# A change to a kernel

A Trainium2 kernel in raw Bass. Each change is traced through the code before it is run; then its result is given, and at the end why.

## The inputs

From the reference program:

~~~python
D_MODEL = 1024
BATCH = 1
SEQ = 256
DEPTH = 2
CHUNK = 64
HEAD_DIM = 64
SWA_HEADS = 8
SWA_KV_HEADS = 2
SWA_GROUP = SWA_HEADS // SWA_KV_HEADS
SWA_WINDOW = 128
SWA_WIN_CHUNKS = (SWA_WINDOW + CHUNK - 1) // CHUNK
RWKV_HEADS = 4
RWKV_W_RANK = 64
RWKV_A_RANK = 64
RWKV_G_RANK = 128
RWKV_GN_EPS = 64e-5
FOX_HEADS = 4
FOX_BLOCK = 128
DSA_HEADS = 4
IDX_HEADS = 4
IDX_DIM = 64
DSA_TOPK_MAX = 256
DSA_BLOCK = 128
D_FF = 2816
N_EXPERTS = 8
TOP_K = 2
D_FF_EXPERT = 1408
N_DENSE = (DEPTH + 1) // 2
N_MOE = DEPTH // 2
N_BRANCHES = 4
DN_ALPHA = (2 * DEPTH) ** 0.25
DN_BETA = (8 * DEPTH) ** -0.25
LN_EPS = 1e-5
ATTN_SCALE = HEAD_DIM ** -0.5
IDX_SCALE = IDX_DIM ** -0.5
IDX_W_SCALE = IDX_HEADS ** -0.5
SWA_Q = SWA_HEADS * HEAD_DIM
SWA_KV = SWA_KV_HEADS * HEAD_DIM
RWKV_W = RWKV_HEADS * HEAD_DIM
FOX_W = FOX_HEADS * HEAD_DIM
DSA_W = DSA_HEADS * HEAD_DIM
MIX_WIDTHS = (SWA_Q, RWKV_W, FOX_W, DSA_W)
MIX_WIDTH = SWA_Q + RWKV_W + FOX_W + DSA_W
D_IN = sum(IN_GROUPS)
def setup_inputs(seed=0):
    out = dict(first_inputs(seed))
    for name, value in second_inputs(seed + 1).items():
        if name != "x":
            out[name + "_2"] = value
    return out
def setup_inputs(seed=0):
    import zlib
    import numpy as np
    out = dict(_drawn_inputs(seed))
    spreads = {}
    factors = {'swa_sinks': 8.0,
     'rwkv_w_up': 7.309,
     'rwkv_a0': 6.648,
     'rwkv_k_k': 7.495,
     'rwkv_k_a': 3.299,
     'rwkv_gn_g': 4.112,
     'rwkv_gn_b': 6.802,
     'gate_bias': 3.128,
     'router_b': 3.87,
     'norm_mem_q_2': 8.0,
     'norm_mem_kv_2': 8.0,
     'ev_q_gain_2': 8.0,
     'ev_k_gain_2': 8.0,
     'ev_b_s_2': 4.086,
     'ev_ln_g_2': 5.612,
     'ev_ln_b_2': 8.0,
     'od_b_g_2': 8.0,
     'od_o_gain_2': 3.782,
     'xa_q_gain_2': 8.0,
     'xa_k_gain_2': 8.0}
    for name, (base, spread) in spreads.items():
        noise = np.random.default_rng([zlib.crc32(name.encode()), seed]).standard_normal(out[name].shape)
        drawn = base * np.exp(spread * noise) if base else spread * noise
        out[name] = jnp.asarray(drawn.astype(out[name].dtype))
    for name, factor in factors.items():
        out[name] = (out[name] * factor).astype(out[name].dtype)
    return out
~~~

## The kernel

This version passes the check below. Parts that the changes do not touch are left out, as marked.

~~~python
import numpy as np
import concourse.bass as bass
from concourse import mybir
from contextlib import ExitStack
P = 128
S = 256
NT = S // P
D = 1024
KT = D // P
HD = 64
DEPTH = 2
CH = 64
NCH = S // CH
DFF = 2816
FT = DFF // P
NEXP = 8
# ... lines 17 to 32 left out
NCOLS = 0
# ... lines 34 to 90 left out
def cols_units(n, jobs=1):
# ... lines 92 to 99 stand in the diff
GLA_COLS = [4, 5, 6, 7, 0, 1, 2, 3, 8, 9, 10, 11]
KMIX_COLS = [(512, 128), (2820, 64), (3204, 64)]
TOK_COLS = [(640, 128), (2304, 260), (2884, 64), (3268, 4)]
assert sum(n for _, n in TOK_COLS) == TM_COLS
# ... lines 104 to 108 left out
N_GATES = 16
# ... lines 110 to 113 left out
FFN_UNITS = [("up", 256, 1)] * FT + [("down", 2, 1)] * (FT // 2)
# ... lines 115 to 120 left out
DENSE = 3
# ... lines 122 to 124 left out
NBLK = NEXP - DENSE
# ... lines 126 to 132 stand in the diff
for _name, _units in STAGES:
    U0[_name] = len(PLACES)
    PLACES += _units
STAGE_END = {name: U0[name] + len(units) for name, units in STAGES}
def used_value(u):
    return sum(x[2] for x in PLACES[:u + 1] if x)
# ... lines 139 to 146 left out
def split_value(u):
    return sum(1 for x in PLACES[:u + 1] if x)
def following(u):
    return next((g for g in range(u + 1, len(PLACES)) if PLACES[g]), None)
def before(u, at):
    return next((g for g in range(u - 1, -1, -1) if at[g] == at[u]), None)
JOB0 = {name: used_value(U0[name] - 1) if U0[name] else 0 for name, _ in STAGES}
def attention_units():
    out = {}
    n = 0
    for stage, kinds in (("mix0", (("swa", 4), ("fox", 2), ("dsa", 2))), ("mix1", (("swa", 4), ("fox", 2), ("dsa", 2))),
                         ("ev", (("moba", 4),)), ("xa0", (("cross0", 4),)), ("xa1", (("cross1", 4),))):
        units = [(kind, h, t) for kind, heads in kinds for h in range(heads) for t in range(NT)]
        out[stage] = (n, units)
        n += len(units)
# ... lines 162 to 168 stand in the diff
for _name, _ in STAGES:
    ACT0[_name] = _n
# ... lines 171 to 186 left out
RAW_GATE = 4
# ... lines 188 to 196 left out
assert _n == PIECES * N_EVV
GLA_FILL = [4, 6, 8, 8, 10]
# ... lines 199 to 205 stand in the diff
MERGE_BANKS = (0, 1, 6, 7)
OT0 = {"mix0": 0, "mix1": 2, "ev": 4, "xa0": 8, "gla": 12, "xa1": 20}
# ... lines 208 to 210 left out
PASSES = ["ffn0", "mix1", "moe", "ln_moe", "ev", "xq0", "ffn1", "gla", "xq1", "ffn2"]
PASS_NO = {name: n for n, name in enumerate(PASSES)}
def pass_value(name, t):
# ... lines 214 to 222 stand in the diff
    fp32, i32 = mybir.dt.float32, mybir.dt.int32
# ... lines 224 to 226 left out
    with ctx:
        def sb(name, shape, dt=fp32):
            return ctx.enter_context(nc.sbuf_tensor(name, shape, dt))
        sems = {}
        def sem(name):
            if name not in sems:
                sems[name] = ctx.enter_context(nc.semaphore(name))
            return sems[name]
# ... lines 235 to 237 left out
        def sb(name, shape, dt=fp32, over=None, skip=0):
            n = int(np.prod(shape[1:]))
            if over is None:
                at[name] = place[0]
                place[0] += 4 * n
            else:
                at[name] = at[over] + 4 * skip
            return nc.alloc_sbuf_tensor_at(name, shape, dt, offset=at[name])
# ... lines 246 to 252 left out
        F = sb("F", [P, F_TILES, S])
# ... lines 254 to 276 left out
              (sb("MT1H", [P, KT, S], f32r, "WK"), sb("MT1L", [P, KT, S], f32r, "WK", 8 * S))]
# ... lines 278 to 283 stand in the diff
        PT = sb("PT", [P, 2, S])
        SELS = sb("SELS", [P, 2, NT, SLOTS], f32r, "SMX")
        SEL = sb("SEL", [P, NT, S])
# ... lines 287 to 293 left out
        TINY = sb("TINY", [P, 256])
# ... lines 295 to 301 left out
        def col(name, n=0):
            return COL[:, _AT[name] + n:_AT[name] + n + 1]
# ... lines 304 to 345 left out
        XN = wk(4096, 2048).rearrange("p (t n) -> p t n", t=NT)
# ... lines 347 to 359 left out
        MEM = OT[:, 0:8, :].rearrange("p (t x) n -> p t (x n)", t=NT)
        KTOK = MEM
# ... lines 362 to 386 left out
        def half(b):
            return bank[b][:, :].rearrange("p (h n) -> p h n", h=2)
# ... lines 389 to 395 left out
        def raw(u):
            n = RAW_AT[u]
            return part(RAW[:, n, :] if n < RING else XRAW[:, n - RING, :], u)
        def wlo(u):
            n = RAW_AT[u]
            return part(WL[:, n, :] if n < RING else XWL[:, n - RING, :], u)
        def whi(u):
            n = HIGH_AT[u]
            return part(WH[:, n, :] if n < HALF else XWH[:, n - HALF, :], u)
# ... lines 405 to 432 left out
        def _(sp):
# ... lines 434 to 444 left out
                sp.dma_start(COL[:, :], a["cols"]).then_inc(sem("params_in"), 16)
                sp.dma_start(SROW[:, :], a["srow"].partition_broadcast(P)).then_inc(sem("params_in"), 16)
                sp.dma_start(CST[:, P:NCONST], a["consts"][:, P:NCONST]).then_inc(sem("params_in"), 16)
            def free(u):
                if before(u, RAW_AT) is not None:
                    sp.wait_ge(sem("gemm_done"), used_value(before(u, RAW_AT)))
# ... lines 451 to 454 left out
            def cols(u, w, c0):
                n = PLACES[u][1]
                for k in (0, KT // 2):
                    put(u, raw(u)[:, k:k + KT // 2, :], tiled(w)[:, k:k + KT // 2, c0:c0 + n])
# ... lines 459 to 516 left out
                        sp.wait_ge(sem("gemm_done"), used_value(u0 + i) + RING * (r - 1))
# ... lines 518 to 534 left out
                        sp.wait_ge(sem("gemm_done"), used_value(U0["keys"] + N_KEYS - 1))
# ... lines 536 to 549 left out
            def simple(stage, parts, w_out, out_rows=(0, 2, 4, 6)):
                u = U0[stage]
                for w, blocks in parts:
                    for i in blocks:
                        free(u)
                        cols(u, w, 256 * i)
                        u += 1
                for r0 in out_rows:
                    free(u)
                    rows(u, tiled(w_out), r0)
                    u += 1
# ... lines 561 to 563 left out
            for j in range(N_KEYS):
                free(U0["keys"] + j)
                cols(U0["keys"] + j, a["xa_w_kv_2"][0], 256 * j)
            sp.wait_ge(sem("merge_taken"), 16 * DEPTH)
# ... lines 568 to 574 stand in the diff
                simple(f"xa{L}", [(a["xa_w_q_2"][L], range(4)), (a["xa_w_kv_2"][L], (6, 7))], a["xa_w_out_2"][L])
# ... lines 576 to 581 left out
        def _(pool):
# ... lines 583 to 596 left out
            for L in range(DEPTH):
# ... lines 598 to 615 left out
                if L == 0:
# ... lines 617 to 620 left out
                    for m in range(DEPTH):
                        pool.wait_ge(sem("mn_high"), m + 1)
                        pool.dma_start(saved[2 * m], MN[m][0][:, :, :]).then_inc(sem("mem_saved"), 16)
                        pool.wait_ge(sem("mn_low"), m + 1)
                        pool.dma_start(saved[2 * m + 1], MN[m][1][:, :, :]).then_inc(sem("mem_saved"), 16)
            pool.wait_ge(sem("mem_saved"), 80)
            pool.wait_ge(sem("merge_taken"), 16 * DEPTH)
            pool.dma_start(MKH[:, :, :], saved[0]).then_inc(sem("mt_back"), 16)
            pool.dma_start(MKL[:, :, :], saved[1]).then_inc(sem("mt_back"), 16)
# ... lines 630 to 633 left out
            pool.dma_start(INV, a["cols"][0:8, at:at + 1].rearrange("p a -> (p a)").partition_broadcast(P), allow_slow_non_contiguous=True)\
# ... lines 635 to 641 stand in the diff
            for dst, src in ((ROWS[:, 0:1024], a["ev_b_s_2"][0]), (ROWS[:, 1024:1536], a["ev_ln_g_2"][0]),
# ... lines 643 to 648 left out
            pool.wait_ge(sem("hidden_ready"), OPEN + H0["ffn1"] + FT)
            for w in range(2):
                pool.dma_start(MT[1][w][:, :, :], saved[2 + w]).then_inc(sem("mt_back"), 16)
        @block.tensor
        def _(pe):
# ... lines 654 to 661 left out
            def high_in(u, more=0):
                pe.wait_ge(sem("wh_ready"), split_value(u) + more)
            def low_in(u, more=0):
                pe.wait_ge(sem("wl_ready"), split_value(u) + more)
# ... lines 666 to 681 left out
                    pe.wait_ge(sem("proj_taken"), ACT0[stage] + i - 1)
# ... lines 683 to 697 left out
                last.then_inc(sem("gemm_done"), 1)
            def first_tok(stage, u, norm, src, free=None):
                def high(g, t):
                    for k in range(KT):
                        high_part(norm, t, k)
                        mm(half(g)[:, t, :], XTH[:, k, t * P:(t + 1) * P], whi(u + g)[:, k, :], start=(t == 0 and k == 0), stop=False,
                           skip_group_check=True)
                def low(g, t):
                    for k in range(KT):
                        low_part(norm, t, k)
                        mm(half(g)[:, t, :], XTL[:, k, t * P:(t + 1) * P], whi(u + g)[:, k, :], start=False, stop=False,
                           skip_group_check=True)
                def weight_low(g, t):
                    low_in(u + g)
                    for k in range(KT):
                        last = mm(half(g)[:, t, :], XTH[:, k, t * P:(t + 1) * P], wlo(u + g)[:, k, :], start=False, stop=(k == KT - 1),
                                  skip_group_check=True)
                    return last
                for g in range(2):
                    high_in(u + g)
                    if free is not None:
                        pe.wait_ge(*free)
                    else:
                        bank_free(stage, g)
                    high(g, 0)
                for g in range(2):
                    low(g, 0)
                weight_low(0, 0)
                transposed(norm, src, 1)
                weight_low(1, 0)
                high(0, 1)
                low(0, 1)
                weight_low(0, 1).then_inc(sem("gemm_done"), 1)
                high(1, 1)
                low(1, 1)
                weight_low(1, 1).then_inc(sem("gemm_done"), 1)
# ... lines 734 to 748 left out
                    last.then_inc(sem("gemm_done"), 1)
# ... lines 750 to 776 left out
                    last.then_inc(sem("gemm_done"), 1)
# ... lines 778 to 784 left out
            def tok(stage, u, i, free=None):
                high_in(u)
                if free is not None:
                    pe.wait_ge(*free)
                else:
                    bank_free(stage, i)
                for t in range(NT):
                    dst, tt = half(i % 2)[:, t, :], slice(t * P, (t + 1) * P)
# ... lines 793 to 795 left out
                    low_in(u)
                    for k in range(KT):
# ... lines 798 to 804 stand in the diff
                    if b0 == 0:
                        bank_free(stage, i)
                    for t in range(NT):
                        dst, tt = half(b0 + i % 2)[:, t, :], slice(t * P, (t + 1) * P)
# ... lines 809 to 813 left out
                        for k in range(KT):
                            last = mm(dst, MT[L][0][:, k, tt], wlo(u)[:, k, :], start=False, stop=(k == KT - 1))
                        if t == NT - 1:
# ... lines 817 to 823 stand in the diff
                            last = nc.tensor.transpose(half(K_BANKS[L][h])[:, e, t * P:(t + 1) * P],
                                                       (XN if L else KTOK)[:, t, h * S + e * P:h * S + (e + 1) * P], ident)
# ... lines 826 to 839 left out
                last.then_inc(sem("gemm_done"), 1)
# ... lines 841 to 850 left out
                last.then_inc(sem("gemm_done"), 1)
# ... lines 852 to 859 left out
            def last_pair(u, src, k0s, waits=None, opening=None):
                for t in range(NT):
                    for g in range(2):
# ... lines 863 to 873 left out
                        if t == 1:
                            last.then_inc(sem("gemm_done"), 1)
# ... lines 876 to 882 stand in the diff
                for t in range(NT):
                    for n, x in enumerate((MKH, MKL)):
                        for k in range(KT):
                            mm(dst[:, t, :], x[:, k, t * P:(t + 1) * P], whi(u)[:, k, :], start=(t == 0 and n == 0 and k == 0),
# ... lines 887 to 893 stand in the diff
                        last = mm(dst[:, t, :], MKH[:, k, t * P:(t + 1) * P], wlo(u)[:, k, :], start=False, stop=(k == KT - 1),
                                  skip_group_check=True)
                last.then_inc(sem("gemm_done"), 1)
# ... lines 897 to 903 left out
            def pair_scores(n, unit):
                kind, p, t = unit
                nk, qk, _, _ = pair_at(kind, p, t)
# ... lines 907 to 1037 left out
                                last.then_inc(sem("gemm_done"), 1)
# ... lines 1039 to 1051 left out
                            pe.wait_ge(sem("proj_taken"), ACT0[stage] + N_TAKEN)
# ... lines 1053 to 1186 left out
                pe.wait_ge(sem("proj_taken"), ACT0[stage] + N_TAKEN + N_GATES)
# ... lines 1188 to 1199 left out
                                last.then_inc(sem("gemm_done"), 1)
# ... lines 1201 to 1222 left out
                last.then_inc(sem("gemm_done"), 1)
# ... lines 1224 to 1255 left out
            def moe():
# ... lines 1257 to 1267 left out
                    pe.wait_ge(sem("mt_back"), 32)
# ... lines 1269 to 1312 left out
                    last.then_inc(sem("gemm_done"), 1)
# ... lines 1314 to 1318 left out
                            pe.wait_ge(sem("proj_taken"), ACT0["keys"] + N_KEYS - 1 + n)
# ... lines 1320 to 1336 left out
                        last.then_inc(sem("prep_psum"), 1)
# ... lines 1338 to 1342 left out
                        last.then_inc(sem("prep_psum"), 1)
# ... lines 1344 to 1350 left out
                    last.then_inc(sem("prep_psum"), 1)
# ... lines 1352 to 1375 left out
                    last.then_inc(sem("gemm_done"), 1)
                def down_unit(b, i):
# ... lines 1378 to 1394 left out
                    last.then_inc(sem("gemm_done"), 1)
                def scattered(b):
                    pe.wait_ge(sem("y_high"), b + 1)
                    pe.wait_ge(sem("prep_out"), PREP * (b + 1))
                    if b == 0:
                        pe.wait_ge(sem("expert_y"), DENSE)
                    for x in (YH, YL):
                        if x is YL:
                            pe.wait_ge(sem("expert_y"), DENSE + b + 1)
                        for t in range(NT):
                            for h in range(2):
                                last = mm(bank[2 + 2 * t + h][:, :], SELT[:, b % 2, t * P:(t + 1) * P], x[:, h * 512:(h + 1) * 512],
# ... lines 1407 to 1412 stand in the diff
                    for j in range(2, N_KEYS):
# ... lines 1414 to 1423 left out
                for b in range(NBLK):
                    for n in range(N_EUP):
# ... lines 1426 to 1439 left out
                        if n == 10 and b == 2:
                            pe.wait_ge(sem("prep_out"), PREP * (b + 2))
                            gains()
                    for i in range(N_CHUNKS):
                        down_unit(b, i)
# ... lines 1445 to 1459 stand in the diff
# ... lines 1460 to 1485 left out
                        pe.wait_ge(sem("proj_taken"), ACT0["ev"] + N_EV)
# ... lines 1487 to 1510 left out
                def step(i):
                    if i < 8:
                        if i % 2 == 0:
                            pe.wait_ge(sem("q_ready"), 4 * L + i // 2 + 1)
                        scores(n0 + i, units[i])
                    if i < 4:
                        for _ in range(XA_FILL[i]):
                            next(pieces)
                    if i == 1:
                        queries_turned(3)
                    if 2 <= i < 10:
                        turn(n0 + i - 2, units[i - 2])
                    if i >= 3:
                        if i == 7:
                            pe.wait_ge(sem("proj_taken"), ACT0[stage] + 2)
                        context(n0 + i - 3, units[i - 3])
                for i in range(7):
                    step(i)
                pe.wait_ge(sem("proj_taken"), ACT0[stage] + 2)
# ... lines 1530 to 1568 left out
                pe.wait_ge(sem("proj_taken"), ACT0["gla"] + 4)
# ... lines 1570 to 1613 left out
        def _(act):
            av = nc.scalar.activation
            chain = [0]
            def step(ins):
                chain[0] += 1
                ins.then_inc(sem("act_step"), 1)
                act.wait_ge(sem("act_step"), chain[0])
# ... lines 1621 to 1631 left out
            def split_high(u, loaded=0, jobs=0):
                act.wait_ge(sem(f"slot_loaded{RAW_AT[u]}"), loaded_value(u) + loaded)
                if before(u, HIGH_AT) is not None:
                    act.wait_ge(sem("gemm_done"), used_value(before(u, HIGH_AT)) + jobs)
                av(whi(u), raw(u), ACT.Copy).then_inc(sem("wh_ready"), 1)
# ... lines 1637 to 1640 left out
                av(whi(0)[:, 4:8, :], raw(0)[:, 4:8, :], ACT.Copy).then_inc(sem("wh_ready"), 1)
# ... lines 1642 to 1663 left out
            def memory_high(L):
                act.wait_ge(sem("hidden_ready"), OPEN + H0["ffn0"] + FT)
                for k in range(KT):
                    last = av(MN[L][0][:, k, :], MTN[:, k, :], ACT.Copy, scale=col(f"norm_kv{L}", k))
# ... lines 1668 to 1674 stand in the diff
                for t in range(NT):
# ... lines 1676 to 1678 left out
            def kv_out(stage, n0, L, j, first=0):
                i = n0 + j - first
                act.wait_ge(sem("gemm_done"), JOB0[stage] + i + 1)
                b = half(i % 2)
                if j < 4:
                    act.wait_ge(sem("proj_taken"), ACT0[stage] + i)
                    last = av(XN[:, :, 256 * j:256 * (j + 1)], b, ACT.Copy)
                    for t in range(NT):
                        at = 32 + 4 * t + j
                        last = av(SEL[:, t, :], b[:, t, :], ACT.Square, accum_out=TINY[:, at:at + 1])
                else:
                    last = av(KV_V[L][:, :, 256 * (j - 4):256 * (j - 3)], b, ACT.Copy)
# ... lines 1691 to 1698 stand in the diff
                    for e in range(2):
                        last = av(F[:, 16 + 2 * h + e, :], half(K_BANKS[L][h])[:, e, :], ACT.Copy, scale=col(f"xk_gain{L}", e))
                last.then_inc(sem("k_ready"), 1)
            def proj(stage, i, outs, unread=0):
                act.wait_ge(sem("gemm_done"), JOB0[stage] + i + unread + 1)
                for dst, src, fn, bias in outs:
                    last = av(dst, src, fn) if bias is None else av(dst, src, fn, bias=bias)
                last.then_inc(sem("proj_taken"), 1)
# ... lines 1707 to 1765 left out
                    act.wait_ge(sem("gemm_done"), JOB0[stage] + i + 1)
                    for e in range(2):
                        last = av(UPS[:, i, e, :], half(UP_BANKS[i][e])[:, 1, :], ACT.Copy)
                    last.then_inc(sem("proj_taken"), 1)
# ... lines 1770 to 1895 left out
            def root(name, t):
                centred = name in ("ffn0", "mix1", "moe", "ln_moe")
                if name == "ev":
                    act.wait_ge(sem("normed"), pass_value("ln_moe", t))
                else:
                    act.wait_ge(sem("summed"), NT * SUM_NO[name] + t + 1)
                if centred:
                    sq = av(SQ, X[:, t, :], ACT.Square, bias=TINY[:, 124 + t:125 + t], accum_out=TINY[:, 64 + t:65 + t])
                else:
                    sq = av(SQ if name == "ev" else XN[:, t, :], X[:, t, :], ACT.Square, accum_out=TINY[:, 64 + t:65 + t])
                step(sq)
                av(TINY[:, 66 + t:67 + t], TINY[:, 64 + t:65 + t], ACT.Sqrt, scale=1.0 / D,
                   bias=col("eps_ln" if centred else "eps_rms")).then_inc(sem("root_ready"), 1)
# ... lines 1909 to 1922 left out
                act.wait_ge(sem("gemm_done"), job + 1 + more)
# ... lines 1924 to 1949 left out
            def moe():
# ... lines 1951 to 1953 left out
                        act.wait_ge(sem("prep_psum"), PREP * b + h + 1)
# ... lines 1955 to 1957 left out
                        act.wait_ge(sem("prep_psum"), PREP * b + h + 3)
# ... lines 1959 to 1961 left out
                    act.wait_ge(sem("prep_psum"), PREP * (b + 1))
# ... lines 1963 to 1966 left out
                    act.wait_ge(sem("gemm_done"), used_value(u0 + len(EXP_UNITS) * b + min(2 * c + 1, N_EUP - 1)))
# ... lines 1968 to 1977 left out
                    act.wait_ge(sem("gemm_done"), used_value(u0 + len(EXP_UNITS) * (b + 1) - 1))
                    av(YH[:, :].rearrange("p (h n) -> p h n", h=2), PS[:, 6:8, :], ACT.Copy).then_inc(sem("y_high"), 1)
                av(TINY[:, 78:79], col("eps_rms"), ACT.Sqrt)
                keys = U0["keys"]
# ... lines 1982 to 1992 left out
                key_out(0)
                split_high(keys + 2)
# ... lines 1995 to 2005 stand in the diff
                        act.wait_ge(sem("gemm_done"), job + n + 1)
# ... lines 2007 to 2012 left out
                    for i in range(N_CHUNKS):
# ... lines 2014 to 2023 stand in the diff
                            gathered_high(0)
                for b in range(NBLK):
                    for n in range(len(EXP_UNITS)):
# ... lines 2027 to 2044 left out
                        if n == 13 and b == 2:
# ... lines 2046 to 2048 left out
                            av(COS, COS, ACT.Sin, scale=-1.0, bias=col("half_pi")).then_inc(sem("rope_table"), 1)
                        u = u0 + len(EXP_UNITS) * b + n + 2
                        if u <= STAGE_END["moe"]:
# ... lines 2052 to 2063 stand in the diff
            def ev():
# ... lines 2065 to 2093 left out
                def beside(i):
# ... lines 2095 to 2097 left out
                    if i == 7:
# ... lines 2099 to 2105 stand in the diff
                out_product(u0 + N_EV + N_EVV, 1)
            def xa(L):
# ... lines 2108 to 2111 left out
                def query_roots(i):
                    act.wait_ge(sem("gemm_done"), JOB0[stage] + i + 1)
# ... lines 2114 to 2126 left out
                    act.wait_ge(sem("gemm_done"), JOB0[stage] + 4 + j + 1)
                    av(KV_V[L][:, :, 512 + 256 * j:768 + 256 * j], half(4 + j), ACT.Copy).then_inc(sem("proj_taken"), 1)
# ... lines 2129 to 2154 left out
            def gla():
# ... lines 2156 to 2193 left out
                def out_roots(t):
                    act.wait_ge(sem("go_psum"), 2 * t + 1)
                    for h in range(4):
                        last = av(NQ[:, h * S:(h + 1) * S], half(4 + 2 * t + h // 2)[:, h % 2, :], ACT.Square,
                                  accum_out=TINY[:, 128 + 4 * t + h:129 + 4 * t + h])
                    step(last)
                    av(TINY[:, 136 + 4 * t:140 + 4 * t], TINY[:, 128 + 4 * t:132 + 4 * t], ACT.Sqrt, scale=1.0 / S,
                       bias=col("eps_rms")).then_inc(sem("go_root"), 1)
# ... lines 2202 to 2211 left out
                keys_and_values(range(0, 2))
# ... lines 2213 to 2219 stand in the diff
                out_product(u0 + N_GLA + N_KV, 1)
# ... lines 2221 to 2241 left out
        def _(dve):
# ... lines 2243 to 2245 left out
            def step(ins):
                chain[0] += 1
                ins.then_inc(sem("dve_step"), 1)
                dve.wait_ge(sem("dve_step"), chain[0])
# ... lines 2250 to 2253 left out
            def cols(t, lo, n):
                return t[:, lo:lo + n]
            def stt(out, in0, scalar, in1, op0, op1, **kw):
                return v.scalar_tensor_tensor(out=out, in0=in0, scalar=scalar, in1=in1, op0=op0, op1=op1, **kw)
            def low(u, more=0):
                dve.wait_ge(sem("wh_ready"), split_value(u) + more)
                v.tensor_tensor(wlo(u), raw(u), whi(u).bitcast(fp32), ALU.subtract).then_inc(sem("wl_ready"), 1)
            def xt_low(name, t, gain=None):
                tt = slice(t * P, (t + 1) * P)
                for b in range(2):
                    dve.wait_ge(sem("xth_ready"), 4 * NORM_NO[name] + 2 * t + b + 1)
                    four = slice(4 * b, 4 * b + 4)
                    src = bank[2 + 2 * t + b][:, :].rearrange("p (k n) -> p k n", k=4)
                    if gain is None:
                        last = v.tensor_tensor(XTL[:, four, tt], src, XTH[:, four, tt].bitcast(fp32), ALU.subtract)
                    else:
                        for i in range(4):
                            last = stt(XTL[:, 4 * b + i, tt], src[:, i, :], col(gain, 4 * b + i),
                                       XTH[:, 4 * b + i, tt].bitcast(fp32), ALU.mult, ALU.subtract)
                    last.then_inc(sem("xt_ready"), 1)
# ... lines 2274 to 2286 left out
            def memory_low(L):
                dve.wait_ge(sem("mn_high"), L + 1)
                for k in range(KT):
# ... lines 2290 to 2301 stand in the diff
            def pair_scaled(n, unit):
# ... lines 2303 to 2355 left out
                    dve.wait_ge(sem("proj_taken"), a0 + i + 1)
# ... lines 2357 to 2363 left out
                dve.wait_ge(sem("proj_taken"), a0 + 4)
# ... lines 2365 to 2415 left out
                dve.wait_ge(sem("proj_taken"), a0 + N_TAKEN)
# ... lines 2417 to 2568 left out
                                dve.wait_ge(sem("gemm_done"), used_value(gates + N_GATES - 1) + j + 1)
# ... lines 2570 to 2587 left out
            def product_done(stage, t):
# ... lines 2589 to 2592 left out
                else:
                    dve.wait_ge(sem("gemm_done"), used_value(STAGE_END[stage] - 1))
            def layer_norm(k, stage, name, u):
# ... lines 2596 to 2604 left out
                                           ALU.add, ALU.mult), "summed")
# ... lines 2606 to 2612 stand in the diff
# ... lines 2613 to 2625 left out
            def moe_norm(t):
# ... lines 2627 to 2634 left out
                yield
# ... lines 2636 to 2646 stand in the diff
            def tokens_low(t):
                dve.wait_ge(sem("tokens_high"), t + 1)
                v.tensor_tensor(XKL[:, t, :], X[:, t, :], XKH[:, t, :].bitcast(fp32), ALU.subtract)
            def residual(stage, t, name):
                product_done(stage, t)
                for h in range(2):
                    hc = slice(h * 512, (h + 1) * 512)
# ... lines 2654 to 2660 stand in the diff
                residual(former, 0, "summed")
# ... lines 2662 to 2753 left out
            def moe():
# ... lines 2755 to 2790 left out
                            dve.wait_ge(sem("gemm_done"), used_value(first + len(DENSE_UNITS) * (p + 1) - 1))
# ... lines 2792 to 2803 left out
                def dense(p):
# ... lines 2805 to 2812 left out
                    for i in range(N_CHUNKS):
# ... lines 2814 to 2817 left out
                            step(v.tensor_scalar(X[:, i - 2, :], X[:, i - 2, :], ALPHA, None, ALU.mult))
# ... lines 2819 to 2825 stand in the diff
                            signal(ins, "gains_spread")
# ... lines 2827 to 2829 left out
                def selected(b):
                    if b >= 2:
                        dve.wait_ge(sem("prep_psum"), PREP * (b - 1))
                    signal(v.tensor_tensor(SELS[:, b % 2, :, :], iota.unsqueeze(1).to_broadcast([P, NT, SLOTS]),
                                           VALL[:, :, DENSE + b:DENSE + b + 1].to_broadcast([P, NT, SLOTS]), ALU.is_equal), "sel_ready")
                def gathered_low(b):
                    for h in range(2):
                        dve.wait_ge(sem("prep_out"), PREP * b + h + 3)
                        tokens = slice((b % 2) * P, (b % 2 + 1) * P)
                        v.tensor_tensor(XTL[:, 4 * h:4 * h + 4, tokens], bank[6 + h][:, :].rearrange("p (k n) -> p k n", k=4),
                                        XTH[:, 4 * h:4 * h + 4, tokens].bitcast(fp32), ALU.subtract).then_inc(sem("xg_low"), 1)
# ... lines 2841 to 2849 left out
                def hidden_low(b, c):
                    dve.wait_ge(sem("e_high"), N_CHUNKS * b + c + 1)
                    m = EXP_DOWN[c]
                    v.tensor_tensor(EHL[:, 2 * c:2 * c + m, :], bank[c % 2][:, 0:m * P].rearrange("p (m n) -> p m n", m=m),
                                    EHH[:, 2 * c:2 * c + m, :].bitcast(fp32), ALU.subtract).then_inc(sem("e_low"), 1)
                def y_low(b):
                    dve.wait_ge(sem("y_high"), b + 1)
                    v.tensor_tensor(YL[:, :].rearrange("p (h n) -> p h n", h=2), PS[:, 6:8, :],
                                    YH[:, :].bitcast(fp32).rearrange("p (h n) -> p h n", h=2), ALU.subtract).then_inc(sem("expert_y"), 1)
# ... lines 2859 to 2861 left out
# ... lines 2862 to 2868 stand in the diff
                    dense(p)
                for b in range(NBLK):
# ... lines 2871 to 2887 left out
            def ev():
                u0 = U0["ev"]
                for i in range(4):
                    low(u0 + 2 + i)
                    dve.wait_ge(sem("proj_taken"), ACT0["ev"] + i + 1)
                    sq = NQ[:, (i % 2) * 512:(i % 2 + 1) * 512]
                    x = XN[:, :, 256 * i:256 * (i + 1)]
                    step(v.tensor_tensor(sq.rearrange("p (t n) -> p t n", t=NT), x, x, ALU.mult))
# ... lines 2896 to 2901 stand in the diff
                                            tril.unsqueeze(1).to_broadcast([P, 4, P]), ALU.mult)
# ... lines 2903 to 2933 left out
                dve.wait_ge(sem("proj_taken"), ACT0["ev"] + 6)
# ... lines 2935 to 2968 left out
                        dve.wait_ge(sem("proj_taken"), ACT0["ev"] + 8)
# ... lines 2970 to 3011 left out
            def gla():
# ... lines 3013 to 3053 left out
                        dve.wait_ge(sem("proj_taken"), ACT0["gla"] + 9 + m // 2)
# ... lines 3055 to 3078 left out
                def out_low(t):
                    for n, (lo, hi) in enumerate(PAIRS):
                        tt = slice(t * P, (t + 1) * P)
# ... lines 3082 to 3090 left out
                out_scaled(1)
# ... lines 3092 to 3098 stand in the diff
                for i in range(7, N_KV + 4):
# ... lines 3100 to 3109 left out
            layer_norm(1, "ffn0", "mix1", U0["mix1"])
            mix(1)
# ... lines 3112 to 3124 stand in the diff
            rms_norm("xa0", "ffn1", "norm_ffn0", U0["ffn1"])
            ffn("ffn1")
# ... lines 3127 to 3132 left out
def kernel(**inputs):
# ... lines 3134 to 3136 left out
    def tiles(v):
        return np.asarray(v).reshape(-1, P).T
    cols = np.zeros((P, NCOLS), np.float32)
    def put(name, block):
        cols[:, _AT[name]:_AT[name] + block.shape[1]] = block
    for L in range(DEPTH):
# ... lines 3143 to 3176 left out
~~~

## The check

Each version is built for the chip and then run in the instruction-level simulator with its race detector on. The run must end, and the outputs must be finite and agree with the reference within bounds. A version can fail by a data race, a semaphore race, a deadlock, NaN or inf, wrong values, a read of memory that it has not written, or a refusal by the build. The simulator fills memory that was never written with NaN and refuses most reads of bytes that still belong to an earlier tile.

## Change 1, to the kernel above

~~~diff
--- before.py
+++ after.py
@@ -92,8 +92,8 @@
     return [("cols", 256, jobs)] * n
 OUT_UNITS = [("down", 2, 1)] * 4
 N_EV, N_GLA, N_KV = 10, 12, 6
-N_KEYS = 4
-N_EVV = N_KV - N_KEYS
+N_KEYS = 3
+N_EVV = N_KV - N_KEYS - 1
 XA_UNITS = cols_units(4 + 2) + OUT_UNITS
 EV_COLS = [0, 1, 2, 3, 8, 9, 6, 7, 4, 5]
 EV_ROWS = [4, 6, 0, 2]
@@ -126,7 +126,7 @@
 PREP = 5
 STAGES = [("mix0", MIX_UNITS), ("ffn0", FFN_UNITS), ("mix1", MIX_UNITS), ("keys", cols_units(N_KEYS)),
           ("moe", DENSE_UNITS * DENSE + EXP_UNITS * NBLK),
-          ("ev", cols_units(N_EV + N_EVV) + OUT_UNITS), ("xa0", XA_UNITS), ("ffn1", FFN_UNITS),
+          ("key3", cols_units(1)), ("ev", cols_units(N_EV + N_EVV) + OUT_UNITS), ("xa0", XA_UNITS), ("ffn1", FFN_UNITS),
           ("gla", cols_units(N_GLA + N_KV) + OUT_UNITS), ("xa1", XA_UNITS), ("ffn2", FFN_UNITS)]
 PLACES = []
 U0 = {}
@@ -162,7 +162,7 @@
     return out
 UNITS = attention_units()
 N_TAKEN = N_FEATS + 1
-TAKEN_BY_ACT = {"mix0": N_TAKEN + N_GATES, "ffn0": 0, "mix1": N_TAKEN + N_GATES, "keys": N_KEYS, "moe": 0, "ev": N_EV + N_EVV, "xa0": 2, "ffn1": 0,
+TAKEN_BY_ACT = {"mix0": N_TAKEN + N_GATES, "ffn0": 0, "mix1": N_TAKEN + N_GATES, "keys": N_KEYS, "moe": 0, "key3": 1, "ev": N_EV + N_EVV, "xa0": 2, "ffn1": 0,
                 "gla": N_GLA + N_KV, "xa1": 2, "ffn2": 0}
 ACT0 = {}
 _n = 0
@@ -199,7 +199,7 @@
 assert sum(GLA_FILL) == PIECES * N_KV
 K_BANKS = ((2, 3, 4, 5), (0, 1, 6, 7))
 MEM_BANKS = (0, 1, 6, 7)
-KEY_BANKS = (1, 7)
+KEY_BANKS = (7, 1, 7)
 XA_FILL = [3, 3, 3, 3]
 OPEN = 2
 UP_BANKS = ((0, 1), (6, 7))
@@ -214,9 +214,11 @@
     if name in ("ln_moe", "ev"):
         return NT * PASS_NO["ln_moe"] + 2 * t + 1 + (name == "ev")
     return NT * PASS_NO[name] + t + 1
+def root_value(name, t):
+    return NT * PASS_NO[name] + t + 1
 SUMMED = [name for name in PASSES if name != "ev"]
 SUM_NO = {name: n for n, name in enumerate(SUMMED)}
-NORMED_STAGES = [name for name, _ in STAGES if name != "keys"]
+NORMED_STAGES = [name for name, _ in STAGES if name not in ("keys", "key3")]
 FRONT0 = {name: n + DENSE * (n >= 3) for n, name in enumerate(NORMED_STAGES)}
 AFTER = {name: NORMED_STAGES[n + 1] for n, name in enumerate(NORMED_STAGES[:-1])}
 def program(nc, a, out):
@@ -278,6 +280,7 @@
         MKH, MKL = sb("MKH", [P, KT, S], f32r, "G"), sb("MKL", [P, KT, S], f32r, "G", 24 * S)
         MN = [(sb("MN0H", [P, KT, S], f32r, "WK", 8 * S), sb("MN0L", [P, KT, S], f32r, "WK", 16 * S)),
               (sb("MN1H", [P, KT, S], f32r, "OT"), sb("MN1L", [P, KT, S], f32r, "G"))]
+        ML = [sb("ML0H", [P, KT, S], f32r, "F"), sb("ML0L", [P, KT, S], f32r, "F", 8 * S)]
         MTN = G[:, 0:8, :]
         saved = nc.dram_tensor("memory_halves", [2 * DEPTH, P, KT, S], f32r, kind="Internal").ap()
         SMX = sb("SMX", [P, 4, S])
@@ -568,7 +571,9 @@
             sp.wait_ge(sem("routing"), 2)
             for j in range(NEXP):
                 expert(j, sp.value_load(IDS[0:1, j:j + 1], min_val=0, max_val=NEXP - 1))
-            simple("ev", [(a["ev_w_in_2"][0], EV_COLS), (a["xa_w_kv_2"][0], range(N_KEYS, N_KV))], a["ev_w_out_2"][0], EV_ROWS)
+            free(U0["key3"])
+            cols(U0["key3"], a["xa_w_kv_2"][0], 256 * N_KEYS)
+            simple("ev", [(a["ev_w_in_2"][0], EV_COLS), (a["xa_w_kv_2"][0], range(N_KEYS + 1, N_KV))], a["ev_w_out_2"][0], EV_ROWS)
             for L in range(DEPTH):
                 if L == 1:
                     simple("gla", [(a["od_w_in_2"][0], GLA_COLS), (a["xa_w_kv_2"][1], range(N_KV))], a["od_w_out_2"][0])
@@ -635,7 +640,14 @@
                 .then_inc(sem("pos_loaded"), 16)
             pool.wait_ge(sem("gemm_done"), used_value(U0["moe"] + DENSE * len(DENSE_UNITS) - 1))
             rows("ffn", 1, 1)
-            pool.wait_ge(sem("gemm_done"), used_value(STAGE_END["moe"] - 1))
+            pool.wait_ge(sem("prep_psum"), PREP * (NBLK - 1) + 2)
+            for w in range(2):
+                pool.dma_start(ML[w][:, :, :], saved[w]).then_inc(sem("mt_back"), 16)
+            first = U0["ev"]
+            pool.wait_ge(sem("wl_ready"), split_value(U0["key3"]))
+            pool.wait_ge(sem("wh_ready"), split_value(first))
+            nc.gpsimd.tensor_tensor(wlo(first), raw(first), whi(first).bitcast(fp32), ALU.subtract).then_inc(sem("wl_ready"), 1)
+            pool.wait_ge(sem("gemm_done"), used_value(U0["key3"]))
             for w in range(2):
                 pool.dma_start(MT[0][w][:, :, :], saved[w]).then_inc(sem("mt_back"), 16)
             pool.wait_ge(sem("normed"), pass_value("ln_moe", 1))
@@ -798,7 +810,7 @@
                         last = mm(dst, XTH[:, k, tt], wlo(u)[:, k, :], start=False, stop=(k == KT - 1))
                 last.then_inc(sem("gemm_done"), 1)
             def kv_pieces(stage, n0, L, count=N_KV, b0=0):
-                pe.wait_ge(sem("mt_back"), 32 * L + 64)
+                pe.wait_ge(sem("mt_back"), 32 * L + 96)
                 for j in range(count):
                     u, i = U0[stage] + n0 + j, n0 + j
                     high_in(u)
@@ -817,7 +829,7 @@
                             last.then_inc(sem("gemm_done"), 1)
                         yield
             def keys_turned(L):
-                pe.wait_ge(sem("k_scaled"), L + 1)
+                pe.wait_ge(sem("k_scaled"), L + 2)
                 for h in range(4):
                     for e in range(2):
                         for t in range(NT):
@@ -876,7 +888,7 @@
                         elif g == 1:
                             last.then_inc(sem("front_done"), 1)
             def key_high(j):
-                u, dst = U0["keys"] + j, half(KEY_BANKS[j % 2])
+                u, dst = U0["keys"] + j, half(KEY_BANKS[j])
                 high_in(u)
                 if j >= 2:
                     pe.wait_ge(sem("proj_taken"), ACT0["keys"] + j - 1)
@@ -887,7 +899,7 @@
                                stop=False, skip_group_check=True)
                         yield
             def key_low(j):
-                u, dst = U0["keys"] + j, half(KEY_BANKS[j % 2])
+                u, dst = U0["keys"] + j, half(KEY_BANKS[j])
                 low_in(u)
                 for t in range(NT):
                     for k in range(KT):
@@ -1407,6 +1419,22 @@
                                           start=(b == 0 and x is YH), stop=(b == NBLK - 1 and x is YL), skip_group_check=True)
                             if x is YL and b == NBLK - 1:
                                 last.then_inc(sem(("front_done", "moe_out")[t]), 1)
+                def last_key():
+                    u, dst = U0["key3"], half(6)
+                    high_in(u)
+                    pe.wait_ge(sem("mt_back"), 64)
+                    for t in range(NT):
+                        tt = slice(t * P, (t + 1) * P)
+                        for n, x in enumerate(ML):
+                            for k in range(KT):
+                                mm(dst[:, t, :], x[:, k, tt], whi(u)[:, k, :], start=(t == 0 and n == 0 and k == 0), stop=False,
+                                   skip_group_check=True)
+                    low_in(u)
+                    for t in range(NT):
+                        for k in range(KT):
+                            last = mm(dst[:, t, :], ML[0][:, k, t * P:(t + 1) * P], wlo(u)[:, k, :], start=False, stop=(k == KT - 1),
+                                      skip_group_check=True)
+                    last.then_inc(sem("gemm_done"), 1)
                 def keys_ended():
                     for _ in range(2):
                         next(highs[1])
@@ -1445,15 +1473,17 @@
                         if i == 1:
                             hidden_turned(b, N_CHUNKS - 1)
                 scattered(NBLK - 1)
+                last_key()
                 transposed("ev", XN, 0)
             def ev():
                 u0 = U0["ev"]
-                first_tok("ev", u0, "ev", XN)
+                first_tok("ev", u0, "ev", XN, (sem("proj_taken"), ACT0["key3"]))
                 for i in range(1, 6):
                     if i > 1:
                         tok("ev", u0 + i, i)
                     if i == 1:
                         pe.wait_ge(sem("gm_loaded"), 80)
+                        pe.wait_ge(sem("proj_taken"), ACT0["key3"] + 1)
                         for g in range(8):
                             last = nc.tensor.transpose(bank[6 + g // 4][:, (g % 4) * P:(g % 4 + 1) * P], WS[:, g, :], ident)
                         last.then_inc(sem("ev_psum"), 1)
@@ -1668,7 +1698,7 @@
                 last.then_inc(sem("mn_high"), 1)
             def key_out(j):
                 act.wait_ge(sem("gemm_done"), JOB0["keys"] + j + 1)
-                av(KTOK[:, :, 256 * j:256 * (j + 1)], half(KEY_BANKS[j % 2]), ACT.Copy).then_inc(sem("proj_taken"), 1)
+                av(KTOK[:, :, 256 * j:256 * (j + 1)], half(KEY_BANKS[j]), ACT.Copy).then_inc(sem("proj_taken"), 1)
             def key_squares(j):
                 if j == 0:
                     act.wait_ge(sem("proj_taken"), ACT0["keys"] + N_KEYS)
@@ -1691,8 +1721,17 @@
                 last.then_inc(sem("proj_taken"), 1)
                 if j == 3:
                     act.wait_ge(sem("proj_taken"), ACT0[stage] + i + 1)
-            def key_roots(L):
-                av(TINY[:, 40:48], TINY[:, 32:40], ACT.Sqrt, scale=1.0 / 256, bias=col("eps_rms")).then_inc(sem("k_root"), 1)
+            def key_roots(heads):
+                squares, roots = (TINY[:, c:c + 8].rearrange("p (t h) -> p t h", t=NT)[:, :, heads] for c in (32, 40))
+                av(roots, squares, ACT.Sqrt, scale=1.0 / 256, bias=col("eps_rms")).then_inc(sem("k_root"), 1)
+            def last_key_out():
+                act.wait_ge(sem("gemm_done"), JOB0["key3"] + 1)
+                b = half(6)
+                for t in range(NT):
+                    last = av(SEL[:, t, :], b[:, t, :], ACT.Square, accum_out=TINY[:, 35 + 4 * t:36 + 4 * t])
+                step(last)
+                key_roots(slice(N_KEYS, N_KEYS + 1))
+                av(KTOK[:, :, 256 * N_KEYS:256 * (N_KEYS + 1)], b, ACT.Copy).then_inc(sem("proj_taken"), 1)
             def keys_out(L):
                 act.wait_ge(sem("kt_psum"), L + 1)
                 for h in range(4):
@@ -1995,11 +2034,10 @@
                 act.wait_ge(sem("router_top"), 1)
                 av(TINY[:, 70:72], TINY[:, 68:70], ACT.Exp).then_inc(sem("router_out"), 1)
                 key_out(1)
-                split_high(keys + 3)
                 first = U0["moe"]
-                for i in range(2):
-                    key_out(2 + i)
-                    split_high(first + i)
+                split_high(first)
+                key_out(2)
+                split_high(first + 1)
                 for p in range(DENSE):
                     u, h, job = first + len(DENSE_UNITS) * p, H0["moe"] + ET * p, JOB0["moe"] + len(DENSE_UNITS) * p
                     for n in range(ET):
@@ -2014,10 +2052,10 @@
                         split_high(u + ET + i + 2)
                         if p == 0 and i < NT:
                             tokens_high(i)
-                        if p == 0 and i >= NT:
+                        if p == 0 and NT <= i < NT + N_KEYS:
                             key_squares(i - NT)
                         if p == 0 and i == N_CHUNKS - 1:
-                            key_roots(0)
+                            key_roots(slice(0, N_KEYS))
                         if p == DENSE - 1 and i == 1:
                             gathered_out(0)
                         if p == DENSE - 1 and i == 3:
@@ -2052,12 +2090,14 @@
                             split_high(u)
                 y_high(NBLK - 1)
                 av(TINY[:, 78:79], col("eps_rms"), ACT.Sqrt)
-                for name in ("ln_moe", "ev"):
-                    root(name, 0)
+                split_high(U0["ev"])
+                root("ln_moe", 0)
+                root("ln_moe", 1)
+                root("ev", 0)
                 split_high(U0["ev"] + 1)
                 xt_out("ev", 0, "norm_mix0")
-                for name in ("ln_moe", "ev"):
-                    root(name, 1)
+                root("ev", 1)
+                last_key_out()
                 xt_out("ev", 1, "norm_mix0")
             def tok_out(stage, i, c0, fn=ACT.Copy, dst=V2):
                 proj(stage, i, [(dst[:, :, c0:c0 + 256], half(i % 2), fn, None)])
@@ -2099,7 +2139,7 @@
                         ot_high(PAIRS[0:1], n0 + 4, OTWH)
                 def behind(i):
                     for j in EV_DONE[i]:
-                        kv_out("ev", N_EV, 0, N_KEYS + j, N_KEYS)
+                        kv_out("ev", N_EV, 0, N_KEYS + 1 + j, N_KEYS + 1)
                         ahead(u0 + N_EV + j + 1)
                 attention("ev", beside, behind)
                 ot_high(PAIRS[1:2], n0 + n_units, OTWH)
@@ -2213,7 +2253,7 @@
                 out_roots(1)
                 keys_and_values(range(2, 4))
                 out_high(0)
-                key_roots(1)
+                key_roots(slice(0, 4))
                 keys_and_values(range(4, 5))
                 out_high(1)
                 keys_and_values(range(5, N_KV))
@@ -2290,12 +2330,14 @@
                     last = stt(MN[L][1][:, k, :], MTN[:, k, :], col(f"norm_kv{L}", k), MN[L][0][:, k, :].bitcast(fp32),
                                ALU.mult, ALU.subtract)
                 last.then_inc(sem("mn_low"), 1)
-            def keys_scaled(L):
-                dve.wait_ge(sem("k_root"), L + 1)
-                step(v.reciprocal(TINY[:, 48:56], TINY[:, 40:48]))
+            def keys_scaled(n, keys, lo, hi):
+                dve.wait_ge(sem("k_root"), n)
+                roots, scales = (TINY[:, c:c + 8].rearrange("p (t h) -> p t h", t=NT)[:, :, lo:hi] for c in (40, 48))
+                step(v.reciprocal(scales, roots))
                 for t in range(NT):
-                    k4 = (XN if L else KTOK)[:, t, :].rearrange("p (h d) -> p h d", h=4)
-                    ins = v.tensor_tensor(k4, k4, TINY[:, 48 + 4 * t:52 + 4 * t].unsqueeze(2).to_broadcast([P, 4, S]), ALU.mult)
+                    k4 = keys[:, t, lo * S:hi * S].rearrange("p (h d) -> p h d", h=hi - lo)
+                    ins = v.tensor_tensor(k4, k4, TINY[:, 48 + 4 * t + lo:48 + 4 * t + hi].unsqueeze(2).to_broadcast([P, hi - lo, S]),
+                                          ALU.mult)
                 signal(ins, "k_scaled")
             MASK = {"swa": window, "fox": causal, "moba": causal, "dsa": SEL}
             LAYER = [0]
@@ -2606,7 +2648,7 @@
                 def centred(t):
                     step(stt(XN[:, t, :], X[:, t, :], TINY[:, 124 + t:125 + t], ROWS[:, 0:D], ALU.add, ALU.mult))
                 def scaled_up(t):
-                    dve.wait_ge(sem("root_ready"), pass_value(name, t))
+                    dve.wait_ge(sem("root_ready"), root_value(name, t))
                     step(v.reciprocal(TINY[:, 68 + t:69 + t], TINY[:, 66 + t:67 + t]))
                     signal(stt(X[:, t, :], XN[:, t, :], TINY[:, 68 + t:69 + t], ROWS[:, D:2 * D], ALU.mult, ALU.add), "normed")
                 added(0)
@@ -2636,11 +2678,11 @@
                 dve.wait_ge(sem("rows_loaded"), 32 * 2 * DEPTH)
                 step(stt(x, X[:, t, :], TINY[:, 124 + t:125 + t], ROWS[:, 0:D], ALU.add, ALU.mult))
                 yield
-                dve.wait_ge(sem("root_ready"), pass_value("ln_moe", t))
+                dve.wait_ge(sem("root_ready"), root_value("ln_moe", t))
                 step(v.reciprocal(TINY[:, 68 + t:69 + t], TINY[:, 66 + t:67 + t]))
                 signal(stt(X[:, t, :], x, TINY[:, 68 + t:69 + t], ROWS[:, D:2 * D], ALU.mult, ALU.add), "normed")
                 yield
-                dve.wait_ge(sem("root_ready"), pass_value("ev", t))
+                dve.wait_ge(sem("root_ready"), root_value("ev", t))
                 step(v.reciprocal(TINY[:, 68 + t:69 + t], TINY[:, 66 + t:67 + t]))
                 signal(v.tensor_scalar(x, X[:, t, :], TINY[:, 68 + t:69 + t], None, ALU.mult), "normed")
                 yield
@@ -2654,7 +2696,7 @@
                     ins = v.tensor_tensor(X[:, t, hc], bank[2 + 2 * t + h][:, :], X[:, t, hc], ALU.add)
                 signal(ins, name)
             def normed(name, t):
-                dve.wait_ge(sem("root_ready"), pass_value(name, t))
+                dve.wait_ge(sem("root_ready"), root_value(name, t))
                 step(v.reciprocal(TINY[:, 68 + t:69 + t], TINY[:, 66 + t:67 + t]))
                 signal(v.tensor_scalar(XN[:, t, :], X[:, t, :], TINY[:, 68 + t:69 + t], None, ALU.mult), "normed")
             def rms_norm(former, name, gain, u):
@@ -2819,7 +2861,7 @@
                         if p == 1 and i == 2:
                             selected(0)
                         if p == 1 and i == 3:
-                            keys_scaled(0)
+                            keys_scaled(1, KTOK, 0, N_KEYS)
                         if p == DENSE - 1 and i == 0:
                             for w, name in enumerate(("q_gain", "k_gain")):
                                 ins = v.tensor_scalar(SEL[:, 0, HD * w:HD * (w + 1)], ident[:, 0:HD], col(name), None, ALU.mult)
@@ -2862,7 +2904,6 @@
                 low(U0["keys"] + 1)
                 low(U0["keys"] + 2)
                 ordered()
-                low(U0["keys"] + 3)
                 low(first)
                 low(first + 1)
                 for p in range(DENSE):
@@ -2896,6 +2937,8 @@
                     ins = v.tensor_reduce(TINY[:, 128 + 8 * i:136 + 8 * i], sq.rearrange("p (x d) -> p x d", d=HD),
                                           axis=AX, op=ALU.add)
                     if i == 1:
+                        dve.wait_ge(sem("proj_taken"), ACT0["key3"] + 1)
+                        keys_scaled(2, KTOK, N_KEYS, N_KEYS + 1)
                         dve.wait_ge(sem("ev_psum"), 1)
                         for b in range(2):
                             v.tensor_tensor(WST[:, 4 * b:4 * b + 4, :], bank[6 + b][:, :].rearrange("p (i n) -> p i n", i=4),
@@ -3092,7 +3135,7 @@
                 low(u0 + N_GLA + 4)
                 low(u0 + N_GLA + 5)
                 out_low(0)
-                keys_scaled(1)
+                keys_scaled(3, XN, 0, 4)
                 out_gated(1)
                 low(u0 + N_GLA + 6)
                 out_low(1)
@@ -3112,13 +3155,12 @@
             layer_norm(2, "mix1", "moe", U0["moe"])
             moe()
             tiles = [moe_norm(t) for t in range(NT)]
-            for part in range(4):
-                next(tiles[0])
+            for t in (0, 1, 0, 0, 1, 0, 1):
+                next(tiles[t])
+            xt_low("ev", 0, "norm_mix0")
+            next(tiles[1])
+            dve.wait_ge(sem("wl_ready"), split_value(U0["ev"]))
             low(U0["ev"] + 1)
-            next(tiles[1])
-            xt_low("ev", 0, "norm_mix0")
-            for part in range(1, 4):
-                next(tiles[1])
             xt_low("ev", 1, "norm_mix0")
             ev()
             xa(0, "ev")
~~~

### Trace

1. The diff, hunk by hunk.
 - Constants: `N_KEYS` 4→3; `N_EVV` stays 6-3-1 = 2.
 - `STAGES` gains `("key3", cols_units(1))` between moe and ev; `TAKEN_BY_ACT` gains `"key3": 1`.
 - `KEY_BANKS` becomes (7, 1, 7), indexed by `j`.
 - `root_value` is separate from `pass_value`; `NORMED_STAGES` drops key3.
 - `ML` is two [P, 8, 256] halves over `F`, words 0 to 16*S.
 - SP loads key3 before ev.
 - Pool: DMA into `ML`, a `tensor_tensor` for ev's unit 0 low half, then `MT[0]` after key3's product.
 - PE: `mt_back` 96 in `kv_pieces`, `k_scaled` L+2, `last_key` in bank 6, new waits in `ev`.
 - ACT: `key_roots(heads)`, `last_key_out`, reordered splits and roots.
 - DVE: `keys_scaled(n, keys, lo, hi)`, `root_value` waits, reordered `moe_norm` parts, one `low` removed.

2. Unit and take counts. Before: keys 4, moe, ev. Now: keys 3, moe, key3 1, ev. `ACT0["ev"]` keeps its value, and `JOB0` and `used_value` come from `PLACES`. ev's key/value pieces are `range(4, 6)`, two units; `kv_out("ev", N_EV, 0, N_KEYS + 1 + j, N_KEYS + 1)` gives i = N_EV + j and j in {4, 5}, the value branch. This closes.

3. Key banks. Is bank 7 free for key 2? `key_high(2)` waits `ACT0["keys"] + 1`, which is key 0 taken from bank 7. The later wait `ACT0["keys"] + N_KEYS - 1 + n` was 3 for n = 0 (key 2 out of bank 1) and 4 for n = 1 (key 3 out of bank 7). It becomes 2 (key 1 out of bank 1) and 3 (key 2 out of bank 7), so the swapped tuple keeps it right. What used bank 7 just before key 0 stands in omitted lines; no claim rests there.

4. First ACT splits in moe. After `key_out(1)` comes `split_high(first)`, then `key_out(2)`, then `split_high(first + 1)`. If the high ring has two places, `first` follows key 1 and `first + 1` follows key 2, each already multiplied when its `key_out` returns. DVE runs `low(first)`, `low(first + 1)` in the same order and drops only the removed unit. No cycle.

5. `key_squares` now runs at i = 2, 3, 4, `key_roots(slice(0, 3))` at i = 5. The root reads TINY columns 32..34 and 36..38, all from keys 0..2. Whether the last `key_squares` waits for its accumulators is in omitted lines (1676 to 1678); the printed lines do not decide it.

6. `ML` over `F`. Pool waits `PREP * (NBLK - 1) + 2` = 5*4 + 2 = 22. ACT's steps for a block wait `PREP * b + h + 1` and then `PREP * b + h + 3`, and `gathered_low` follows the latter pair, so the first two increments look like the gather of tokens and the next two its transposes. Value 22 means block 4's first two PE steps have completed. Which names alias `F` is left out, so the match to the token halves is plausible, not shown. Printed `F` users, `F[:, 16 + 2 * h + e, :]`, lie above the 16 tiles taken.

7. `mt_back`. MKH/MKL give 32, ML 64, MT[0] 96, MT[1] 128. Can ML's increments satisfy the PE wait for 32 early? They are issued after `prep_psum` 22, which PE raises later than the keys. Can MT[0] fill the wait for 64? It waits `gemm_done` of key3, raised after that wait. `kv_pieces` wants 96 and 128, and MT[1] is issued only after ffn1's `hidden_ready`. This closes.

8. Two writers of `wl_ready`. The ACT loop stops at `u <= STAGE_END["moe"]`, which is now key3's index, so moe's tail splits key3. DVE's matching loop is omitted; the old explicit `low(U0["ev"] + 1)` shows that it ended at the unit after moe, now key3. Pool waits `wl_ready >= split_value(key3)` and `wh_ready >= split_value(ev 0)`, writes, increments. DVE waits `wl_ready >= split_value(U0["ev"])` before `low(U0["ev"] + 1)`. Each value thus has one possible producer, in order. `raw` is covered through ACT's slot wait. The Pool operands `wlo`, `raw`, `whi` are all SBUF, so the Trainium skill's PSUM page (GpSimd cannot touch PSUM) is not broken.

9. `last_key` in bank 6. Last users of bank 6: `y_high` (ACT) and `y_low` (DVE) read `PS[:, 6:8, :]`. `scattered(4)` waits `y_high` 5 and `expert_y` DENSE + 5 before, so both reads have ended. The start flag stands only at t = 0, n = 0, k = 0. The Trainium skill's PSUM page says this clears written-bits over the whole bank, so t = 1's first product overwrites; the low weights then add to both halves. The next bank 6 writer, ev's `WS` transposes, waits `ACT0["key3"] + 1`, incremented by the Copy that is the last ACT read. This closes.

10. Cycle check at the joint. ACT: `y_high`, split ev 0, roots ln_moe 0 and 1, root ev 0, split ev 1, `xt_out` 0, root ev 1, `last_key_out`, `xt_out` 1. DVE parts in the order 0,1,0,0,1,0,1: both sums, tile 0 centred, tile 0 ln_moe, tile 1 centred, tile 0 ev, tile 1 ln_moe; then `xt_low` 0, tile 1 ev, the Pool wait, `low(ev 1)`, `xt_low` 1.
 `split_high(ev 1)` may wait for key3's product. PE needs for it only ML, key3's halves and the scatter, none of which needs a later ACT step. `xt_out` 0 needs `normed` 8 from tile 0's ev part, which needs root 9, already issued. Root ev 1 needs `normed` 9, issued before `xt_low` 0. Tile 1's ev part needs root 10, ahead of `last_key_out`. `first_tok` waits only `ACT0["key3"]` for its banks, so it does not wait on the new take. No cycle.

11. Root and norm values. `root_value`: ln_moe 7, 8; ev 9, 10, matching ACT's order. `normed` increments: ln_moe 0 = 7, ev 0 = 8, ln_moe 1 = 9, ev 1 = 10, matching `pass_value`. Does root ev 0 overwrite TINY 66 before tile 0's reciprocal? It waits `normed` 7, which follows that reciprocal. Pool's ROWS reload waits 9, after the last ROWS read. This closes.

12. Key scaling. `k_root` counts 1, 2, 3 and `keys_scaled` waits the same. In ev, at i = 1, DVE waits key3's take before touching `KTOK` columns 768 to 1023. `last_key_out` squares into TINY 35 and 39, steps, then roots that head alone. `k_scaled` 2 and 3 fit `keys_turned(L)`. The slice with one head gives [P, 1, S], legal. SEL as scratch: PE's `gains()` in block 2 precedes key3's product on PE. How `ins` of the `tensor_reduce` is later signalled stands in omitted lines; if it were a `step`, the new inner step could be met early, but nothing printed shows that.

13. Weighing. Every printed count, bank and wait closes. The riskiest new access is Pool's write of ev's first low half on a semaphore shared with DVE; `dve.wait_ge(sem("wl_ready"), split_value(U0["ev"]))` closes it. The remaining risk lies in omitted aliasing of `F`, the earlier use of bank 7, and the accumulator wait of `key_squares`. The forecast is a pass.

Verdict before the run: it passes the check (chance of passing: 68 in 100).

### Result

The version passed the check. It also gave the right result on a Trainium2 chip.

## Why change 1 passed

A near version failed with a semaphore race:

~~~text
SemaphoreRace: Pool (I-2402) increments semaphore 128:mt_back from 64 to 80 and is not ordered after PE (I-11816)'s wait for it >= 64, which can be met by Pool (I-2396) (incremented it to 48), Pool (I-2397) (incremented it to 64) and also by Pool (I-2397) (incremented it to 64) and this update: on hardware the wait may pass after either.
~~~

From that version to this one:

~~~diff
--- before.py
+++ after.py
@@ -648,5 +648,5 @@
             pool.wait_ge(sem("wh_ready"), split_value(first))
             nc.gpsimd.tensor_tensor(wlo(first), raw(first), whi(first).bitcast(fp32), ALU.subtract).then_inc(sem("wl_ready"), 1)
-            pool.wait_ge(sem("gemm_done"), used_value(STAGE_END["moe"] - 1))
+            pool.wait_ge(sem("gemm_done"), used_value(U0["key3"]))
             for w in range(2):
                 pool.dma_start(MT[0][w][:, :, :], saved[w]).then_inc(sem("mt_back"), 16)
~~~

The place most easily broken is `mt_back`, one semaphore counting four pairs of Pool copies. Each copy adds 16: MKH/MKL reach 32, `ML` 64, `MT[0]` 96, `MT[1]` 128. In `last_key`, `pe.wait_ge(sem("mt_back"), 64)` must be met by the `MKH`/`MKL` and `ML` copies, with no increment from `MT[0]`.

The line that keeps it right is `pool.wait_ge(sem("gemm_done"), used_value(U0["key3"]))`. PE raises that value on the last product of `last_key`, after its wait for 64, so `MT[0]` is issued only once that wait has passed.

The near version waited for `used_value(STAGE_END["moe"] - 1)` there. PE raises that before it reaches `last_key`, so nothing put the wait, or the landing of the `ML` copies, ahead of `MT[0]`. The message matches: I-2396 and I-2397, likely the `ML` copies, reach 48 and 64; the update from 64 to 80 is likely the first `MT[0]` copy, and I-11816 likely the wait in `last_key`.

The ordering rule comes from the message. The Trainium skill's DMA page gives the mechanism: copies in flight that share a semaphore can fill a wait before the earlier one has landed. PE could then read an unfinished `ML`; not run on a chip for the near version.

The trace in hindsight. The forecast was right. Step 7 decided it: it asked whether `MT[0]` could fill the wait for 64 and closed that with the `gemm_done` wait on key3, the very line by which the near version differs. Step 13 ranked the shared `wl_ready` as the riskiest access instead, though step 7 held the one that the near version broke.

Step 2 is false in "i = N_EV + j and j in {4, 5}": the code has `i = n0 + j - first`, with `first` = 4, so i is 10 and 11.

Step 4 guessed a high ring of two places. Steps 3, 5, 6 and 12 left doubts on omitted lines: bank 7's earlier user, the accumulator waits, the aliases of `F`, the signalling of `ins`. The simulator pass found no fault there, and the chip result was right.

To carry over. When a change adds a pair of DMAs to a semaphore that already counts others, check that each later increment is issued only after an event that the waiting engine raises past its earlier wait, or only after the increments which that wait counts have arrived. An earlier product of the same engine does not order them.
